# A change to a kernel

A Trainium2 kernel in Tile for eight cores. Each change is traced through the code before it is run; then its result is given, and at the end why.

## The inputs

From the reference program:

~~~python
D_MODEL = 1024
BATCH = 1
SEQ = 512
DEPTH = 2
CHUNK = 128
A_GROUPS = 4
A_GROUP_DIM = 128
A_WIDTH = A_GROUPS * A_GROUP_DIM
DIL_WINDOWS = (128, 512, 2048)
DIL_RATES = (1, 4, 16)
N_DIL = 3
B_HEADS = 8
B_HEAD_DIM = 64
B_WIDTH = B_HEADS * B_HEAD_DIM
ROPE_DIM = B_HEAD_DIM // 4
ROPE_THETA = 500000.0
C_WIDTH = 512
C_KERNEL = 31
D_WIDTH = 512
D_KERNEL = 3
D_FF = -(-8 * D_MODEL // (3 * 256)) * 256
EPS = 1e-6
NEG_INF = -1e30
AB_IN = 2 * A_WIDTH + 3 * N_DIL * B_HEADS * B_HEAD_DIM
AB_OUT = A_WIDTH + B_WIDTH
CD_IN = 2 * C_WIDTH + 3 * D_WIDTH
CD_OUT = C_WIDTH + D_WIDTH
N_AB = (DEPTH + 1) // 2
N_CD = DEPTH // 2
kernel_name = 'hybrid_gmlp_dilattn_conformer_shortconv'
_drawn_inputs = setup_float32
def setup_float32(seed: int = 0) -> dict:
    key = jax.random.key(0)
    ks = jax.random.split(key, 24)
    f32 = jnp.float32
    def nrm(k, shape, scale):
        return jax.random.normal(k, shape, f32) * scale
    def gain(k, shape):
        return 1.0 + 0.05 * jax.random.normal(k, shape, f32)
    return {
        'x': jax.random.normal(ks[0], (BATCH, SEQ, D_MODEL), f32),
        'ab_norm_g': gain(ks[1], (N_AB, D_MODEL)),
        'ab_w_in': nrm(ks[2], (N_AB, D_MODEL, AB_IN), D_MODEL ** -0.5),
        'sgu_norm_g': gain(ks[3], (N_AB, A_WIDTH)),
        'sgu_norm_b': nrm(ks[4], (N_AB, A_WIDTH), 0.02),
        'sgu_w': nrm(ks[5], (N_AB, A_GROUPS, CHUNK, CHUNK), 0.5 * CHUNK ** -0.5),
        'sgu_bias': gain(ks[6], (N_AB, A_GROUPS, CHUNK)),
        'q_norm_g': gain(ks[7], (N_AB, N_DIL, B_HEAD_DIM)),
        'k_norm_g': gain(ks[8], (N_AB, N_DIL, B_HEAD_DIM)),
        'ab_w_out': nrm(ks[9], (N_AB, AB_OUT, D_MODEL), AB_OUT ** -0.5),
        'cd_norm_g': gain(ks[10], (N_CD, D_MODEL)),
        'cd_w_in': nrm(ks[11], (N_CD, D_MODEL, CD_IN), D_MODEL ** -0.5),
        'conv_c_w': nrm(ks[12], (N_CD, C_KERNEL, C_WIDTH), C_KERNEL ** -0.5),
        'conv_c_b': nrm(ks[13], (N_CD, C_WIDTH), 0.02),
        'c_ln_g': gain(ks[14], (N_CD, C_WIDTH)),
        'c_ln_b': nrm(ks[15], (N_CD, C_WIDTH), 0.02),
        'conv_d_w': nrm(ks[16], (N_CD, D_KERNEL, D_WIDTH), D_KERNEL ** -0.5),
        'cd_w_out': nrm(ks[17], (N_CD, CD_OUT, D_MODEL), CD_OUT ** -0.5),
        'ffn_norm_g': gain(ks[18], (DEPTH, D_MODEL)),
        'ffn_w_gate': nrm(ks[19], (DEPTH, D_MODEL, D_FF), D_MODEL ** -0.5),
        'ffn_w_up': nrm(ks[20], (DEPTH, D_MODEL, D_FF), D_MODEL ** -0.5),
        'ffn_w_down': nrm(ks[21], (DEPTH, D_FF, D_MODEL), D_FF ** -0.5),
    }
def setup_float32(seed=0):
    import zlib
    import numpy as np
    out = dict(_drawn_inputs(seed))
    spreads = {}
    factors = {'sgu_norm_g': 5.646,
     'sgu_norm_b': 26.966,
     'q_norm_g': 8.0,
     'k_norm_g': 8.0,
     'conv_c_b': 4.637,
     'c_ln_g': 3.362,
     'c_ln_b': 8.0,
     'sgu_bias': 3.072}
    for name, (base, spread) in spreads.items():
        noise = np.random.default_rng([zlib.crc32(name.encode()), seed]).standard_normal(out[name].shape)
        drawn = base * np.exp(spread * noise) if base else spread * noise
        out[name] = __import__('jax').numpy.asarray(drawn.astype(out[name].dtype))
    for name, factor in factors.items():
        out[name] = (out[name] * factor).astype(out[name].dtype)
    return out
def setup_inputs():
    return {k: jnp.asarray(v).astype(jnp.bfloat16) for k, v in setup_float32(0).items()}
~~~

## The kernel

This version passes the check below. Parts that the changes do not touch are left out, as marked.

~~~python
import numpy as np
import ml_dtypes
import concourse.bass as bass
from concourse import mybir
BF = mybir.dt.bfloat16
F32 = mybir.dt.float32
I32 = mybir.dt.int32
AF = mybir.ActivationFunctionType
ALU = mybir.AluOpType
AX = mybir.AxisListType
A8 = ("core_a", "core_b", "hbm")
A4 = ("core_a", "core_b")
GROUPS = [list(range(8))]
EPS = 1e-6
# ... lines 15 to 22 stand in the diff
        "sgu_norm_b": (None, A8),
        "sgu_w": (None, A4, None, None),
        "sgu_bias": (None, A4, None),
        "ab_w_out": (None, None, A8),
# ... lines 27 to 38 left out
def _tables():
    ident = np.eye(128, dtype=np.float32)
    ones = np.ones((128, 128), np.float32)
# ... lines 42 to 61 left out
    ang = np.arange(S, dtype=np.float32)[:, None] * inv[None, :].astype(np.float32)
# ... lines 63 to 65 left out
    return ident.astype(ml_dtypes.bfloat16), t2, np.ascontiguousarray(tf)
def kernel(tc, ins, outs):
    nc = tc.nc
    out = outs[0]
    pid = nc.partition_id()
    t1np, t2np, tfnp = _tables()
    d1 = nc.inline_tensor(t1np, name="tab1")
    d2 = nc.inline_tensor(t2np, name="tab2")
    d3 = nc.inline_tensor(tfnp, name="tabf")
# ... lines 75 to 87 stand in the diff
        def ld_x(n):
            sp.dma_start(out=xt[n][:], in_=ins["x"][0, 128 * n : 128 * n + 128, :])
        w1 = T("w1", [128, 8, 11, 64])
        src = ins["ab_w_in"][0].rearrange("(k p) (g c) -> p k g c", p=128, g=11)
        def ld_w1k(k):
            sp.dma_start(out=w1[:, k, 2:8, :], in_=src[:, k, 2:8, bass.ds(pid * 64, 64)])
        def ld_w1g(g):
            sp.dma_start(out=w1[:, :, g, :], in_=src[:, :, g, bass.ds(pid * 64, 64)])
        zz = T("zz", [128, 512])
        dve.memset(zz[:], 0.0)
        za = T("za", [1, 1], F32)
        dve.memset(za[:], 0.0)
        ident = T("ident", [128, 128])
        act.dma_start(out=ident[:], in_=d1[:, :])
        tabf = T("tabf", [128, 4, 32], F32)
        act.dma_start(out=tabf[:].rearrange("p a b -> p (a b)"), in_=d3[:, :])
        act.activation(za[:], za[:], AF.Gelu)
# ... lines 105 to 113 left out
        gp.dma_start(out=vr[0:8], in_=ins["ab_norm_g"][0].rearrange("(k p) -> k p", p=128))
# ... lines 115 to 119 left out
        mh = T("mh", [128, 4], F32)
# ... lines 121 to 127 left out
        sp.dma_start(out=tab2[:], in_=d2[:, :])
        ones, tri, half = tab2[:, 0:128], tab2[:, 128:256], tab2[:, 1664:1666]
# ... lines 130 to 132 left out
        sp.dma_start(out=sgw[:], in_=ins["sgu_w"][0, 0])
        lng = T("lng", [128, 64])
        sp.dma_start(out=lng[:], in_=ins["sgu_norm_g"][0:1, :].to_broadcast([128, 64]))
        lnb = T("lnb", [128, 64])
        sp.dma_start(out=lnb[:], in_=ins["sgu_norm_b"][0:1, :].to_broadcast([128, 64]))
# ... lines 138 to 154 left out
        sp.dma_start(
            out=xs[:],
            in_=ins["x"][0].rearrange("(n p) d -> p n d", p=128)[:, :, bass.ds(pid * 128, 128)],
        )
        wo = [T("wo0", [128, 8, 128]), T("wo1", [128, 8, 128])]
        wn = ["ab_w_out", "cd_w_out"]
        def ld_wo(i):
            for h in range(2):
                sp.dma_start(
                    out=wo[i][64 * h : 64 * h + 64],
                    in_=ins[wn[i]][0, 512 * h : 512 * h + 512].rearrange("(r p) c -> p r c", p=64),
                )
        wg = [T(f"wg{l}", [128, 8, 352]) for l in range(2)]
        wu = [T(f"wu{l}", [128, 8, 352]) for l in range(2)]
        wd = [T("wd0", [128, 3, 1024]), None]
        def ld_gu(l, i):
            t, nm = ((wg[l], "ffn_w_gate"), (wu[l], "ffn_w_up"))[i]
            v = ins[nm][l].rearrange("(k p) c -> p k c", p=128)
            for h in range(2):
                sp.dma_start(out=t[:, 4 * h : 4 * h + 4], in_=v[:, 4 * h : 4 * h + 4])
        def ld_down(l):
            v = ins["ffn_w_down"][l]
            sp.dma_start(out=wd[l][:, 0:2], in_=v[0:256].rearrange("(m p) c -> p m c", p=128))
            sp.dma_start(out=wd[l][0:96, 2], in_=v[256:352])
# ... lines 179 to 195 stand in the diff
            ld_wo(1)
        def late_gu(i):
            t = (wg, wu)[i][1]
            hold(t[0:1, 0, 0:1])
            hold(t[0:1, 4, 0:1])
            ld_gu(1, i)
        def late_down():
# ... lines 203 to 216 stand in the diff
            gp.memset(QC[64:128], 0.0)
            gp.memset(CC[:, 0:32], 0.0)
            gp.memset(EE[0:64, :], 0.0)
            gp.memset(EE[64:128, 0:2], 0.0)
            gp.memset(WC[64:128, 0], 0.0)
            gp.memset(WD[0:64], 0.0)
        shared = []
        recv = {}
        def R(name, shape, dt=BF):
            recv[name] = T(name, shape, dt)
# ... lines 227 to 242 stand in the diff
        sems = dict(zip(recv, cc.sems))
        es.enter_context(tc.manual_schedule(engines={E.PE, E.Activation, E.DVE, E.Pool}))
        def bcast(name, in_ap, **kw):
            dst = recv[name]
            inc = cc.remote_dma_broadcast_einops(dst[:], in_ap, remote_sem=sems[name], **kw)
            cc.wait_inc(sems[name], inc, acquire=[dst[:]])
            return dst
        AG = dict(repeat="R p f -> S p R f")
        A2A = dict(rearrange="R p S f -> S p R f")
        def rsqrt(name, a):
            shp = [128, a.shape[-1]]
            y = T(name + "_y", shp, F32)
            t = T(name + "_t", shp, F32)
            dve.tensor_scalar(y[:].bitcast(I32), a.bitcast(I32), -0.5, MAGIC, op0=ALU.mult, op1=ALU.add)
            yield
            for _ in range(2):
                dve.scalar_tensor_tensor(t[:], y[:], -0.5, y[:], op0=ALU.mult, op1=ALU.mult)
                yield
                dve.tensor_tensor(t[:], t[:], a, op=ALU.mult)
                yield
                dve.scalar_tensor_tensor(y[:], t[:], 1.5, y[:], op0=ALU.add, op1=ALU.mult)
                yield
            return y
        def weave(*gens):
            gens = list(gens)
            while gens:
                for g in list(gens):
                    try:
                        next(g)
                    except StopIteration:
                        gens.remove(g)
        def rsq(name, a, dt=F32):
            r = T(name + "_r", [128, 2], dt)
            gp.tensor_tensor(r[:], a, mh[:, 0:2], op=ALU.pow)
            return r
        ss = T("ss", [128, 4], F32)
        r0 = T("r0", [128, 4], F32)
        hT = [T(f"hT{s}", [128, 8, H]) for s in range(2)]
# ... lines 281 to 304 left out
        def xtr(n):
            for j in range(2):
                pt = PS(f"pt{n}{j}", (128, 4, 128))
# ... lines 308 to 361 left out
        def qk_rs(s):
            dve.tensor_scalar(qss[:, s], qss[:, s], 1.0 / 64, EPS, op0=ALU.mult, op1=ALU.add)
            yield
            qrs[s] = yield from rsqrt(f"qrs{s}", qss[:, s])
        def qk_rope(n):
# ... lines 367 to 382 left out
        def qk_T(s):
            pA = PS(f"ptqa{s}", (128, 2, H), BF)
            pB = PS(f"ptqb{s}", (128, 2, H), BF)
# ... lines 386 to 421 left out
        def v12_mm(c0, c1):
            if not pv12:
                pv12.extend(PS(f"pv{s}", (128, 4, 128)) for s in range(2))
            for c in range(c0, c1):
                for k in range(8):
                    for s in range(2):
                        pe.matmul(
                            pv12[s][64 * s : 64 * s + 64, c], hT[s][:, k, c:H:4], w1[:, k, 9:11, :].rearrange("p a b -> p (a b)"),
                            start=(k == 0), stop=(k == 7), tile_position=(0, 64 * s),
                        )
        def v12_ev():
            for s in range(2):
                r = slice(64 * s, 64 * s + 64)
                act.copy(v12[r], pv12[s][r])
        st = T("st", [128, 2, 4], F32)
# ... lines 437 to 439 left out
        xres = T("xres", [128, 512], F32)
        hid = T("hid", [128, 512])
        fv = T("fv", [128, 41], F32)
# ... lines 443 to 462 left out
        gv = {0: fv[:, 1:2], 1: fv[:, 3:4], 2: fv[:, 2:3]}
        cbias, clng, clnb = fv[:, 4:5], fv[:, 5:6], fv[:, 6:7]
# ... lines 465 to 468 left out
        def residual():
            px = PS("px", (128, 512), BF)
            for n in range(4):
                pe.transpose(px[:, 128 * n : 128 * n + 128], xs[:, n, :], ident[:])
            act.copy(xres[:], px[:])
        def moments(name, Sr, dt):
            t = T(name + "_mt", [128, 4], F32)
            dve.tensor_reduce(t[:], Sr[:].rearrange("p r s -> p s r"), AX.X, ALU.add)
            yield
            v = T(name + "_mv", [128, 2], F32)
            dve.tensor_tensor(v[:], t[:, 0:2], t[:, 0:2], op=ALU.mult)
            yield
            dve.tensor_tensor(v[:], t[:, 2:4], v[:], op=ALU.subtract)
            yield
            dve.tensor_scalar(v[:], v[:], 0.0, EPS, op0=ALU.max, op1=ALU.add)
            yield
            return t, rsq(name, v[:], dt)
        sgm, av = {}, {}
        def sgu_mom(s):
            sgm[s] = yield from moments(f"sg{s}", rst[s], F32)
        def sgu_mix(s):
            t, rv = sgm[s]
            vl = T(f"vl{s}", [128, 2, 64])
            for b in range(2):
# ... lines 493 to 511 stand in the diff
        sm = T("sm", [128, 4], F32)
        ri = T("ri", [128, 4], F32)
        PTt = [T(f"PTs{s}", [128, 2, 4, 128]) for s in range(2)]
        ps_sc = {}
        Pt, Dt = {}, {}
        def scores(s, pr):
# ... lines 518 to 524 stand in the diff
            pe.matmul(ps[:, 256:W], ident[:], tab2[:, mo_ + 512 : mo_ + 512 + 2 * nk], start=False, stop=False, **kw)
            for b in (1, 0):
                n = 2 * s + b
                lo = 128 * (n - 1) if n else 0
                for cs in range(2):
                    c = 2 * pr + cs
                    r = 64 * cs + 32 * b
                    pe.matmul(
                        ps[r : r + 32, (0 if n else 128) : 256], QA[:, 128 * n + c : 128 * n + 128 : 4],
                        kz[0][:, lo : 128 * n + 128], start=False, stop=False, tile_position=(0, r), **kw,
                    )
            for g in range(2):
                for cs in range(2):
                    c = 2 * pr + cs
                    r = 64 * cs
                    pe.matmul(
                        ps[r : r + 64, 256 + nk * g : 256 + nk * g + nk], (QA, QC)[g][:, H * s + c : H * s + H : 4],
                        kz[1 + g][:, c : H * (s + 1) : 4], start=False, stop=(g == 1 and cs == 1), tile_position=(0, r), **kw,
                    )
        def softmax(s, pr):
            W = 256 + 128 * (s + 1)
            i = 2 * s + pr
            c = slice(i, i + 1)
            ps = ps_sc[s, pr]
            dve.tensor_reduce(mx[:, c], ps[:, 0:W], AX.X, ALU.max)
            yield
            dve.tensor_scalar(nm_[:, c], mx[:, c], -0.125, None, op0=ALU.mult)
            yield
            P = T(f"P{i}", [128, 512])
            act.activation(P[:, 0:W], ps[:, 0:W], AF.Exp, bias=nm_[:, c], scale=0.125, accum_out=sm[:, c])
            Pt[s, pr] = P
        def sm_diag(s, pr, late=0):
            for _ in range(late):
                yield
            i = 2 * s + pr
            c = slice(i, i + 1)
            dve.reciprocal(ri[:, c], sm[:, c])
            yield
            D = T(f"D{i}", [128, 128])
            dve.tensor_scalar(D[:], ident[:], ri[:, c], None, op0=ALU.mult)
            Dt[s, pr] = D
            yield
# ... lines 567 to 577 stand in the diff
                cp(dst, pt[:])
            else:
                cp(dst[:, 0:2], pt[:, 0:2])
# ... lines 581 to 587 stand in the diff
                first[0] = False
            P = PTt[s]
            for b in range(2):
                n = 2 * s + b
                for j in (0, 1):
# ... lines 593 to 595 left out
                    mm(po[64:128, 128 * b : 128 * b + 128], v0[:, n - 1 + j, :], rhs)
            for pr in range(2):
                for cs in range(2):
                    c = 2 * pr + cs
                    for g in range(2):
                        mm(
# ... lines 602 to 821 stand in the diff
                pe.matmul(w[:], zz[:, 0:128], zz[:], start=True, stop=True)
        fill(13)
        xsq(0)
# ... lines 825 to 836 left out
        fill(3)
# ... lines 838 to 848 left out
        weave(qk_rs(0))
# ... lines 850 to 852 left out
        weave(qk_rope(0), qk_rope(1))
        qk(3)
        v0_mm()
# ... lines 856 to 862 stand in the diff
        qk_sq(1, (1,))
        sgu_w()
# ... lines 865 to 995 stand in the diff
~~~

## The check

Each version is built for the chip and then run in the instruction-level simulator with its race detector on. The run must end, and the outputs must be finite and agree with the reference within bounds. A version can fail by a data race, a semaphore race, a deadlock, NaN or inf, wrong values, a read of memory that it has not written, or a refusal by the build. The simulator fills memory that was never written with NaN and refuses most reads of bytes that still belong to an earlier tile. Tile gives a tile its slot at its first write; tiles of one tag take their slots in the order in which the code first writes them, while other ready work may be reordered; a deadlock over slots is found when the kernel is built.

## Change 1, to the kernel above

~~~diff
--- before.py
+++ after.py
@@ -15,8 +15,39 @@
 NEG = -1e30
 S = 512
 H = 256
+G, N = 4, 128
 MT = [128, 128, 96]
 MAGIC = float(0x5F3759DF)
+ORDER = """
+mo.0.0 bc.1.1 sc.0 mom sc.1 mo.0.0 mom sm.0 pa.0.0 mo.0.1 mom sm.1 mom pa.0.0 pa.0.0 mom sm.1 mo.0.1 sm.1
+pa.0.0 sm.0 bc.0.1 pa.0.0 pa.0.1 pa.0.1 sm.0 sd.1 mix sd.1 mix bc.1.0 pa.0.1 pt.1 tbl up.0.0.0 sd.0 pt.1 sd.0
+pa.0.0 pa.0.1 smm bc.0.0 pt.0 pa.0.0 up.0.0.1 pa.0.1 pt.0 smm pv pa.0.0 sT pa.0.1 pv up.0.1.0 pa.0.1 pa.0.0 sT
+up.0.0.0 h0.3 h0.2 up.0.0.1 up.0.0.2 up.0.0.0 up.0.0.1 up.0.0.0 up.0.0.1 pa.0.1 up.0.1.1 up.0.0.2 pa.0.1
+up.0.0.2 up.0.1.0 mo.0.2 up.0.0.2 up.0.1.0 up.0.1.1 mo.0.3 up.0.1.0 up.0.1.1 mo.0.2 up.0.1.2 pa.0.2 pa.0.2
+up.0.1.1 mo.0.3 pa.0.3 pa.0.3 lwo pa.0.2 pa.0.3 dn.0.1 up.0.1.2 pa.0.2 dn.0.0 pa.0.3 up.0.1.2 pa.0.2 pa.0.3
+dn.0.0 up.0.1.2 dn.0.1 dn.0.0 dn.0.0 dn.0.1 dn.0.1 lgu.0 dn.0.0 up.0.2.0 pa.0.2 dn.0.0 dn.0.1 pa.0.2 pa.0.3
+dn.0.1 up.0.3.0 pa.0.3 lgu.1 pa.0.2 pa.0.3 up.0.2.1 pa.0.2 pa.0.3 up.0.2.0 up.0.3.0 up.0.2.2 up.0.2.0 up.0.2.1
+up.0.3.0 up.0.2.0 up.0.2.1 ldn up.0.3.0 fs.0 up.0.2.1 up.0.2.2 dn.0.2 up.0.2.2 fs.0 fs.1 pa.1.0 pa.1.0
+up.0.2.2 dn.0.2 pa.1.0 fs.1 up.0.3.1 dn.0.2 pa.1.0 pa.1.0 pa.1.1 pa.1.1 dn.0.2 up.0.3.1 up.0.3.1 up.0.3.2
+dn.0.2 up.0.3.1 dn.0.2 pa.1.1 dn.0.3 pa.1.0 up.0.3.2 pa.1.0 cd.0 pa.1.1 up.0.3.2 pa.1.1 up.0.3.2 dn.0.3 pa.1.0
+fs.2 dn.0.3 pa.1.1 dn.0.3 pa.1.1 pa.1.0 fs.2 cd.0 pa.1.2 pa.1.1 pa.1.2 cd.1 cd.0 dn.0.3 pa.1.1 cd.0 dn.0.3
+cd.0 pa.1.2 ce.1 cd.1 cc.0 pa.1.2 cd.1 pa.1.2 ce.1 cd.1 ce.0 cd.1 cc.0 ce.1 cc.0 fs.3 ce.0 cc.0 pa.1.2 cc.1
+ce.0 pa.1.2 fs.3 cc.0 pa.1.3 pa.1.3 cc.0 pa.1.2 pa.1.3 ce.1 cc.1 cd.2 pa.1.3 cc.1 pa.1.3 pa.1.2 ce.1 cc.0 cc.0
+cc.0 cc.1 cc.0 cc.0 ce.0 cd.2 ce.2 cc.1 ce.0 cd.2 cc.1 cc.0 pa.1.3 ce.3 pa.1.3 ce.2 cc.0 ce.2 cd.3 cc.0 cc.1
+cd.2 cc.0 cc.1 cc.0 cd.2 cc.1 cc.0 cc.1 cc.1 cc.2 pa.1.3 cc.1 ce.2 cc.2 cc.2 cc.1 pa.1.3 cc.2 ce.2 mo.1.0 cc.1
+cc.2 ce.3 cc.1 cc.2 cd.3 cc.1 mo.1.0 cc.1 cd.3 ce.3 pa.2.0 pa.2.0 ce.3 cc.2 cd.3 pa.2.0 cc.2 cd.3 pa.2.0 cc.2
+cc.3 ce.3 pa.2.0 cc.2 cc.2 mo.1.1 cc.3 cc.3 cc.2 cc.3 mo.1.1 up.1.0.0 pa.2.0 cc.2 pa.2.1 pa.2.0 cc.3 pa.2.1
+cc.2 cc.3 cc.2 cc.2 pa.2.0 pa.2.1 up.1.0.1 cc.2 pa.2.0 pa.2.1 cc.3 pa.2.1 up.1.0.0 cc.3 up.1.0.2 up.1.0.0 cc.3
+up.1.0.1 cc.3 up.1.0.0 cc.3 up.1.0.1 mo.1.2 up.1.0.1 up.1.0.2 up.1.1.0 pa.2.1 up.1.0.2 mo.1.2 pa.2.1 pa.2.2
+pa.2.2 up.1.0.2 up.1.1.1 pa.2.2 cc.3 up.1.1.2 pa.2.2 cc.3 pa.2.2 cc.3 cc.3 pa.2.1 cc.3 dn.1.0 cc.3 pa.2.1
+dn.1.0 up.1.1.0 up.1.2.0 up.1.1.1 dn.1.0 pa.2.2 up.1.1.2 up.1.1.0 pa.2.2 up.1.1.1 mo.1.3 up.1.1.2 up.1.1.0
+up.1.1.1 pa.2.2 up.1.1.2 dn.1.1 mo.1.3 pa.2.2 pa.2.3 pa.2.3 dn.1.1 up.1.2.0 pa.2.3 up.1.2.1 dn.1.1 pa.2.3
+pa.2.3 up.1.2.0 dn.1.1 up.1.2.0 up.1.2.1 up.1.2.1 up.1.2.2 pa.2.3 dn.1.1 pa.2.3 up.1.2.1 dn.1.1 up.1.3.0
+up.1.2.2 up.1.2.2 pa.2.3 up.1.3.1 up.1.2.2 pa.2.3 up.1.3.0 up.1.3.2 up.1.3.0 up.1.3.1 up.1.3.0 up.1.3.1 dn.1.2
+up.1.3.1 up.1.3.2 dn.1.3 up.1.3.2 dn.1.2 up.1.3.2 dn.1.0 dn.1.2 dn.1.3 dn.1.2 dn.1.0 dn.1.3 dn.1.0 dn.1.3
+dn.1.2 fin.1 dn.1.2 dn.1.3 fin.0 fin.1 dn.1.3 fin.1 fin.0 fin.2 fin.0 fin.3 fin.2 fin.2 fin.1 fin.3 fin.3
+fin.0 fin.2 fin.3
+"""
 def input_shard_spec():
     return {
         "sgu_norm_g": (None, A8),
@@ -75,13 +106,17 @@
     from contextlib import ExitStack
     with ExitStack() as es:
         pool = es.enter_context(tc.sbuf_pool(name="sb", bufs=1))
-        pp = es.enter_context(tc.psum_pool(name="pp", bufs=8))
+        pps = [es.enter_context(tc.psum_pool(name=f"pp{i}", bufs=4)) for i in range(2)]
+        turn = [0]
         def T(name, shape, dt=BF, tag=None):
             return pool.tile(shape, dt, name=name, tag=tag or name)
         def TT(tag, shape, bufs, dt=BF):
             return pool.tile(shape, dt, name=tag, tag=tag, bufs=bufs)
-        def PS(name, shape=(128, 512), dt=F32):
-            return pp.tile(list(shape), dt, name=name, tag="ps")
+        def PS(name, shape=(128, 512), dt=F32, ring=None):
+            if ring is None:
+                ring = turn[0]
+                turn[0] = 1 - ring
+            return pps[ring].tile(list(shape), dt, name=name, tag=f"ps{ring}")
         act, dve, pe, gp, sp = nc.scalar, nc.vector, nc.tensor, nc.gpsimd, nc.sync
         E = mybir.EngineType
         xt = [T(f"xt{n}", [128, 1024]) for n in range(4)]
@@ -179,17 +214,16 @@
         w2 = T("w2", [128, 8, 5, 64])
         def hold(t):
             dve.memset(t, 0.0)
+        def ld_w2():
+            for d0, s0, st, cnt in ((0, 0, 2, 2), (2, 1, 2, 2), (4, 4, 1, 1)):
+                for a in range(cnt):
+                    sp.dma_start(out=w2[:, :, d0 + a], in_=s2[:, :, s0 + st * a, bass.ds(pid * 64, 64)])
+        s2 = ins["cd_w_in"][0].rearrange("(k p) (g c) -> p k g c", p=128, g=5)
         ld_wo(0)
         ld_gu(0, 0)
         ld_gu(0, 1)
-        def late_down0():
-            hold(wd[0][0:1, 0:3, 0:1])
-            ld_down(0)
-        def late_w2():
-            hold(w2[0:1, 0, 0:5, 0:1])
-            for d0, s0, st, cnt in ((0, 0, 2, 2), (2, 1, 2, 2), (4, 4, 1, 1)):
-                for a in range(cnt):
-                    sp.dma_start(out=w2[:, :, d0 + a], in_=s2[:, :, s0 + st * a, bass.ds(pid * 64, 64)])
+        ld_down(0)
+        ld_w2()
         def late_wo1():
             hold(wo[1][0:1, 0, 0:1])
             hold(wo[1][64:65, 0, 0:1])
@@ -203,14 +237,18 @@
             wd[1] = T("wd1", [128, 3, 1024], tag="w1")
             hold(wd[1][0:1, 0:3, 0:1])
             ld_down(1)
-        s2 = ins["cd_w_in"][0].rearrange("(k p) (g c) -> p k g c", p=128, g=5)
         QA, QC = T("QA", [128, 512]), T("QC", [128, 512])
         kz = [T(f"kz{g}", [128, 512]) for g in range(3)]
         CC = T("CC", [128, 544])
         EE = T("EE", [128, 514])
         WC = T("WC", [128, 16, 64])
         WD = T("WD", [128, 3, 64])
+        c512 = T("c512", [128, 1])
+        c0e = T("c0e", [128, 2], F32)
         def zeros():
+            gp.memset(c512[:], 1.0 / 512)
+            gp.memset(c0e[:, 0:1], 0.0)
+            gp.memset(c0e[:, 1:2], EPS / 8)
             gp.memset(kz[0][64:128], 0.0)
             gp.memset(kz[1][0:64], 0.0)
             gp.memset(kz[2][64:128], 0.0)
@@ -227,16 +265,13 @@
             shared.append(recv[name][:])
         for s in range(2):
             R(f"r_st{s}", [128, 8, 4], F32)
-            for nm in ("h0", "x1", "a0", "x2", "h1", "x3", "a1"):
-                if nm != "a1" or s == 0:
-                    R(f"r_{nm}{s}", [128, 8, H])
-            for nm in ("s1", "s2", "s3"):
-                R(f"r_{nm}{s}", [128, 8, 2], F32)
-            R(f"r_cs{s}", [128, 8, 4], F32)
-        R("r_y0", [128, 2, 8, 128])
-        for q in range(2):
-            R(f"r_a11{q}", [128, 8, 128])
-            R(f"r_y1{q}", [128, 1, 8, 128])
+        for g in range(G):
+            for nm in ("h0", "a0", "h1", "a1"):
+                R(f"r_{nm}{g}", [128, 8, N])
+            for nm in ("x1", "x2", "x3"):
+                R(f"r_{nm}{g}", [128, 8, N + 2])
+            R(f"r_cs{g}", [128, 8, 2], F32)
+            R(f"r_y{g}", [128, 1, 8, 128])
         cc = es.enter_context(
             tc.collective(replica_groups=GROUPS, shared_outs=shared, sems=len(shared))
         )
@@ -493,19 +528,22 @@
                 dve.tensor_scalar(
                     vl[:, b], uv[:, 2 * s + b, 64:128], t[:, b : b + 1], rv[:, b : b + 1], op0=ALU.subtract, op1=ALU.mult
                 )
+            yield
             gp.tensor_tensor(vl[:], vl[:], lng[:].unsqueeze(1).to_broadcast([128, 2, 64]), op=ALU.mult)
             gp.tensor_tensor(vl[:], vl[:], lnb[:].unsqueeze(1).to_broadcast([128, 2, 64]), op=ALU.add)
             vls[s] = vl
         vls = {}
         def sgu_mm(s):
-            pm = PS(f"pm{s}", (128, 2, 64))
+            pm = PS(f"pm{s}", (128, 2, 64), ring=1 if s else None)
             pe.matmul(pm[:].rearrange("p a b -> p (a b)"), wT[:], vls[s][:].rearrange("p n c -> p (n c)"), start=True, stop=True)
+            yield
             av[s] = T(f"av{s}", [128, 2, 64])
             dve.scalar_tensor_tensor(av[s][:], pm[:], sgb, uv[:, 2 * s : 2 * s + 2, 0:64], op0=ALU.add, op1=ALU.mult)
         def sgu_T(s):
-            pa = PS(f"pa{s}", (64, H), BF)
+            pa = PS(f"pa{s}", (64, H), BF, ring=1 if s else None)
             for b in range(2):
                 pe.transpose(pa[:, 128 * b : 128 * b + 128], av[s][:, b], ident[:])
+            yield
             act.copy(hid[0:64, H * s : H * s + H], pa[:])
         mx = T("mx", [128, 4], F32)
         nm_ = T("nmx", [128, 4], F32)
@@ -518,7 +556,7 @@
             nk = 64 * (s + 1)
             W = 256 + 2 * nk
             mo_ = 256 + 640 * s
-            ps = PS(f"sc{s}{pr}")
+            ps = PS(f"sc{s}{pr}", ring=1 if s else None)
             ps_sc[s, pr] = ps
             kw = dict(skip_group_check=True)
             pe.matmul(ps[:, 0:256], ident[:], tab2[:, mo_ + 256 * pr : mo_ + 256 * pr + 256], start=True, stop=False, **kw)
@@ -567,11 +605,12 @@
         def ptp(s, pr):
             nk = 64 * (s + 1)
             P, D = Pt[s, pr], Dt[s, pr]
-            pt = PS(f"ptp{s}{pr}", (128, 4, 128))
+            pt = PS(f"ptp{s}{pr}", (128, 4, 128), ring=1 if s else None)
             for j in range(2):
                 pe.matmul(pt[:, j], P[:, 128 * j : 128 * j + 128], D[:], start=True, stop=True)
             for j in range(2):
                 pe.matmul(pt[0:nk, 2 + j], P[:, 256 + nk * j : 256 + nk * j + nk], D[:], start=True, stop=True)
+            yield
             dst = PTt[s][:, pr]
             cp = act.copy if pr == 0 or s == 0 else dve.tensor_copy
             if s:
@@ -581,7 +620,7 @@
                 cp(dst[0:nk, 2:4], pt[0:nk, 2:4])
         def pv(s):
             nk = 64 * (s + 1)
-            po = PS(f"po{s}")
+            po = PS(f"po{s}", ring=1 if s else None)
             first = [True]
             def mm(o, l, r, last=False):
                 pe.matmul(o, l, r, start=first[0], stop=last, skip_group_check=True, tile_position=(0, 64))
@@ -602,220 +641,218 @@
                             po[64:128, c:H:4], v12[0:nk, c, 64 * g : 64 * g + 64], P[0:nk, pr, 2 + g, 64 * cs : 64 * cs + 64],
                             last=(c == 3 and g == 1),
                         )
+            yield
             act.copy(hid[64:128, H * s : H * s + H], po[64:128, 0:H])
-        def build_conv(h):
+        def pub_h0(g):
+            HR[0, g] = bcast(f"r_h0{g}", seg(hid, g), **AG)
+        def build_conv(h, q):
             o, j0, c0 = ((0, 0, 10), (64, 1, 11))[h]
-            nj = 16 - j0
+            j1, j2 = (j0, 8) if q == 0 else (8, 16)
+            nj = j2 - j1
+            c1 = c0 + 2 * (j1 - j0)
             r = slice(o, o + 64)
             dve.tensor_tensor(
-                WC[r, j0:16],
+                WC[r, j1:j2],
                 ident[r, r].unsqueeze(1).to_broadcast([64, nj, 64]),
-                fv[r, c0 : c0 + 2 * nj - 1 : 2].unsqueeze(2).to_broadcast([64, nj, 64]),
+                fv[r, c1 : c1 + 2 * nj - 1 : 2].unsqueeze(2).to_broadcast([64, nj, 64]),
                 op=ALU.mult,
             )
-            if h:
+            if h and q:
                 dve.tensor_tensor(
                     WD[r], ident[r, r].unsqueeze(1).to_broadcast([64, 3, 64]), fv[r, 7:10].unsqueeze(2).to_broadcast([64, 3, 64]), op=ALU.mult
                 )
         x1 = T("x1", [128, 512], F32, tag="xt0")
         x2 = T("x2", [128, 512], F32, tag="xt1")
         x3 = T("x3", [128, 512], BF)
-        X, Rb, HF, RV, HR = {}, {}, {}, {}, {}
-        def seg(t, s):
-            return t[:, H * s : H * s + H]
-        def mix_out(li, s, xin, xout):
-            ps = PS(f"mo{li}{s}", (128, H))
+        X, Rb, HF, RV, HR, BG = {}, {}, {}, {}, {}, {}
+        xs_ = [x1, x2, x3]
+        def seg(t, g):
+            return t[:, N * g : N * g + N]
+        def mo(li, g):
+            xin, xout = ((xres, x1), (x2, x3))[li]
+            ps = PS(f"mo{li}{g}", (128, N), ring=1)
             for r in range(8):
-                pe.matmul(ps[:], wo[li][:, r, :], HR[li, s][:, r, :], start=(r == 0), stop=(r == 7))
-            dve.tensor_tensor(seg(xout, s), ps[:], seg(xin, s), op=ALU.add)
-        sqs = {}
-        def pub_a(j, s, x):
-            sq = TT(f"xq{s}", [128, H], 1)
-            act.activation(sq[:], seg(x, s), AF.Square)
-            xg = TT(f"xg{s}", [128, H], 1)
-            dve.tensor_scalar(xg[:], seg(x, s), gv[j], None, op0=ALU.mult)
-            X[j, s] = bcast(f"r_x{j + 1}{s}", xg[:], **AG)
-            sqs[j, s] = sq
-        def pub_s(j, s):
-            sq = sqs[j, s]
-            ps = PS(f"pst{j}{s}", (128, 2))
-            for n in range(2):
-                pe.matmul(ps[:, n : n + 1], sq[:, 128 * n : 128 * n + 128], ones[:, 0:1], start=True, stop=True)
-            sl = T(f"sl{j}{s}", [128, 2], F32)
-            dve.tensor_scalar(sl[:], ps[:], 1.0 / 1024, EPS / 8, op0=ALU.mult, op1=ALU.add)
-            bcast(f"r_s{j + 1}{s}", sl[:], **AG)
-        def pub_b(j, s):
-            Sr = recv[f"r_s{j + 1}{s}"]
-            m = T(f"ms{j}{s}", [128, 2], F32)
-            dve.tensor_reduce(m[:], Sr[:].rearrange("p r n -> p n r"), AX.X, ALU.add)
-            return rsq(f"rr{j}{s}", m[:], BF)
-        def bc(name, r, M):
-            ps = PS(f"pb{name}", (128, H))
-            for n in range(2):
-                pe.matmul(ps[0:M, 128 * n : 128 * n + 128], r[:, n : n + 1].to_broadcast([128, M]), ident[:], start=True, stop=True)
-            return ps
-        def pub_c(j, s, r):
-            Rb[j, s] = TT(f"Rb{s}", [128, H], 1)
-            ps = bc(f"rb{j}{s}", r, 128)
-            act.copy(Rb[j, s][:], ps[:])
-        up_ps = {}
-        def up_mm(l, s, m, j):
-            M = MT[m]
+                pe.matmul(ps[:], wo[li][:, r, :], HR[li, g][:, r, :], start=(r == 0), stop=(r == 7))
+            yield
+            dve.tensor_tensor(seg(xout, g), ps[:], seg(xin, g), op=ALU.add)
+        def pa(j, g):
+            x = seg(xs_[j], g)
+            sq = TT(f"xq{g}", [128, N], 1)
+            t = TT(f"xg{g}", [128, N + 2], 1)
+            act.activation(sq[:], x, AF.Square)
+            yield
+            dve.tensor_scalar(t[:, 0:N], x, gv[j], None, op0=ALU.mult)
+            yield
+            ps = PS(f"pst{j}{g}", (128, 1), ring=1)
+            pe.matmul(ps[:], sq[:], ones[:, 0:1], start=True, stop=True)
+            yield
+            dve.tensor_scalar(t[:, N : N + 2].bitcast(F32), ps[:], 1.0 / 1024, EPS / 8, op0=ALU.mult, op1=ALU.add)
+            yield
+            X[j, g] = bcast(f"r_x{j + 1}{g}", t[:], **AG)
+            yield
+            m = T(f"ms{j}{g}", [128, 1], F32)
+            dve.tensor_reduce(m[:], X[j, g][:, :, N : N + 2].bitcast(F32).rearrange("p r o -> p o r"), AX.X, ALU.add)
+            yield
+            r = T(f"rr{j}{g}", [128, 1])
+            gp.tensor_tensor(r[:], m[:], mh[:, 0:1], op=ALU.pow)
+            yield
+            pb = PS(f"pbrb{j}{g}", (128, N), ring=1)
+            pe.matmul(pb[:], r[:].to_broadcast([128, 128]), ident[:], start=True, stop=True)
+            yield
+            Rb[j, g] = TT(f"Rb{g}", [128, N], 1)
+            act.copy(Rb[j, g][:], pb[:])
+        def up(l, g, m):
+            M, j = MT[m], 2 * l
             if m == 0:
-                HF[l, s] = TT(f"hf{s}", [128, 3, H], 1)
-            pg, pu = PS(f"pg{l}{s}{m}", (128, H)), PS(f"pu{l}{s}{m}", (128, H))
-            for w, p in ((wg[l], pg), (wu[l], pu)):
+                HF[l, g] = TT(f"hf{g}", [128, 3, N], 1)
+            p = PS(f"up{l}{g}{m}", (128, 2, N), ring=0)
+            for i, w in enumerate((wg[l], wu[l])):
                 for k in range(8):
-                    pe.matmul(p[0:M], w[:, k, 128 * m : 128 * m + M], X[j, s][:, k, :], start=(k == 0), stop=(k == 7))
-            up_ps[l, s, m] = pg, pu
-        def up_ev(l, s, m, j):
-            M = MT[m]
-            pg, pu = up_ps[l, s, m]
-            a = TT("fa", [128, H], 4)
-            b = TT("fb", [128, H], 4)
-            R_ = Rb[j, s]
-            dve.tensor_tensor(a[0:M], pg[0:M], R_[0:M], op=ALU.mult)
-            act.activation(a[0:M], a[0:M], AF.Silu)
-            dve.tensor_tensor(b[0:M], pu[0:M], R_[0:M], op=ALU.mult)
-            dve.tensor_tensor(HF[l, s][0:M, m], a[0:M], b[0:M], op=ALU.mult)
-        def down(l, s, q=None):
-            o, n = (0, H) if q is None else (128 * q, 128)
-            nm = f"{l}{s}" if q is None else f"{l}{s}{q}"
-            if q:
-                snd = T("snd_q", [128, 8, n])
-            else:
-                snd = TT(f"hT{s}", [128, 8, n], 1)
-            pds = {}
-            def part(d, ms):
-                if d not in pds:
-                    pds[d] = PS(f"pd{nm}{d}", (128, n))
+                    pe.matmul(p[0:M, i], w[:, k, 128 * m : 128 * m + M], X[j, g][:, k, 0:N], start=(k == 0), stop=(k == 7))
+            yield
+            t = TT("fab", [128, 2, N], 6)
+            dve.tensor_tensor(t[0:M], p[0:M], Rb[j, g][0:M].unsqueeze(1).to_broadcast([M, 2, N]), op=ALU.mult)
+            yield
+            act.activation(t[0:M, 0], t[0:M, 0], AF.Silu)
+            yield
+            dve.tensor_tensor(HF[l, g][0:M, m], t[0:M, 0], t[0:M, 1], op=ALU.mult)
+        def dn(l, g):
+            snd = TT(f"snd{g}", [128, 8, N], 1)
+            def part(p, d, ms):
                 for m in ms:
                     M = MT[m]
                     pe.matmul(
-                        pds[d][:], wd[l][0:M, m, 128 * d : 128 * d + 128], HF[l, s][0:M, m, o : o + n], start=(m == 0), stop=(m == 2)
+                        p[:, d % 4], wd[l][0:M, m, 128 * d : 128 * d + 128], HF[l, g][0:M, m], start=(m == 0 and d % 4 == 0), stop=(m == 2),
+                        skip_group_check=True,
                     )
-            nf = 0 if q else 4
-            for d in range(nf):
-                part(d, (0, 1))
-            for d in range(8):
-                if d == 4:
-                    yield
-                part(d, (2,) if d < nf else (0, 1, 2))
-                if d % 2 == 0:
-                    act.copy(snd[:, d], pds[d][:])
-                else:
-                    dve.tensor_copy(snd[:, d], pds[d][:])
-            RV[l, s, q] = bcast(f"r_a{nm}", snd[:], **A2A)
-        def ffn_sum(s, xin, xout):
-            ps = PS(f"fs{s}", (128, H))
+            pA = PS(f"pda{l}{g}", (128, 4, N), ring=1)
+            for d in range(4):
+                part(pA, d, (0, 1))
+            yield
+            for d in range(4):
+                part(pA, d, (2,))
+            yield
+            act.copy(snd[:, 0:4], pA[:])
+            yield
+            pB = PS(f"pdb{l}{g}", (128, 4, N), ring=1)
+            for d in range(4, 8):
+                part(pB, d, (0, 1, 2))
+            yield
+            dve.tensor_copy(snd[:, 4:8], pB[:])
+            yield
+            RV[l, g] = bcast(f"r_a{l}{g}", snd[:], **A2A)
+        def fs(g):
+            ps = PS(f"fs{g}", (128, N), ring=1)
             for r in range(8):
-                pe.matmul(ps[:], ident[:], RV[0, s, None][:, r, :], start=(r == 0), stop=(r == 7))
-            dve.tensor_tensor(seg(xout, s), ps[:], seg(xin, s), op=ALU.add)
+                pe.matmul(ps[:], ident[:], RV[0, g][:, r, :], start=(r == 0), stop=(r == 7))
+            yield
+            dve.tensor_tensor(seg(x2, g), ps[:], seg(x1, g), op=ALU.add)
         hid2 = T("hid2", [128, 512])
-        gbt = T("gbt", [128, 512])
-        cps, b2s = {}, {}
-        def cd_mm(s):
-            p1, p2 = (PS(f"c{i}{s}", (128, H)) for i in (1, 2))
-            Xs = X[1, s]
-            for p, c0 in ((p2, 2), (p1, 0)):
+        def cd(g):
+            t0 = N * g
+            p = PS(f"c{g}", (128, 2, N), ring=0)
+            for i, c0 in ((0, 2), (1, 0)):
                 for k in range(8):
-                    pe.matmul(p[:], w2[:, k, c0 : c0 + 2, :].rearrange("p a b -> p (a b)"), Xs[:, k, :], start=(k == 0), stop=(k == 7))
-            cps[s] = [p1, p2, None]
-        def cd_mm2(s):
-            p3 = PS(f"c3{s}", (128, H))
+                    pe.matmul(
+                        p[:, i], w2[:, k, c0 : c0 + 2, :].rearrange("p a b -> p (a b)"), X[1, g][:, k, 0:N], start=(k == 0), stop=(k == 7)
+                    )
+            yield
+            bg = T(f"bg{g}", [128, 2, N])
+            BG[g] = bg
+            dve.tensor_tensor(bg[:], p[:], Rb[1, g][:].unsqueeze(1).to_broadcast([128, 2, N]), op=ALU.mult)
+            yield
+            th = T(f"th{g}", [64, N])
+            act.activation(th[:], bg[0:64, 0], AF.Tanh, scale=0.5)
+            for o, d in ((0, 30), (64, 31)):
+                yield
+                dve.scalar_tensor_tensor(CC[o : o + 64, d + t0 : d + t0 + N], th[:], 1.0, bg[0:64, 1], op0=ALU.add, op1=ALU.mult)
+        def ce(g):
+            t0 = N * g
+            p = PS(f"ce{g}", (128, N), ring=0)
             for k in range(8):
-                pe.matmul(p3[64:128], w2[:, k, 4, :], X[1, s][:, k, :], start=(k == 0), stop=(k == 7), tile_position=(0, 64))
-            cps[s][2] = p3
-        def cd_ev(s):
-            b2 = T(f"b2{s}", [128, H])
-            b2s[s] = b2
-            dve.tensor_tensor(b2[:], cps[s][1][:], Rb[1, s][:], op=ALU.mult)
-            th = T(f"th{s}", [64, H])
-            ths[s] = th
-            act.activation(th[:], b2[0:64], AF.Tanh, scale=0.5)
-        ths = {}
-        def cd_ev1(s):
-            t0, L = H * s, H
-            th = ths[s]
-            dve.tensor_tensor(seg(gbt, s), cps[s][0][:], Rb[1, s][:], op=ALU.mult)
-            for o, d in ((0, 30), (64, 31)):
-                dve.scalar_tensor_tensor(
-                    CC[o : o + 64, d + t0 : d + t0 + L], th[:], 1.0, gbt[0:64, t0 : t0 + L], op0=ALU.add, op1=ALU.mult
-                )
-        def cd_ev2(s):
-            t0, L = H * s, H
-            b3 = T(f"b3{s}", [128, L])
-            dve.tensor_tensor(b3[64:128], cps[s][2][64:128], Rb[1, s][64:128], op=ALU.mult)
-            dve.tensor_tensor(EE[64:128, 2 + t0 : 2 + t0 + L], b3[64:128], b2s[s][64:128], op=ALU.mult)
-        def conv_d(s):
-            t0, L = H * s, H
-            pd_ = PS(f"pdc{s}", (128, H))
+                pe.matmul(p[64:128], w2[:, k, 4, :], X[1, g][:, k, 0:N], start=(k == 0), stop=(k == 7), tile_position=(0, 64))
+            yield
+            b3 = T(f"b3{g}", [128, N])
+            dve.tensor_tensor(b3[64:128], p[64:128], Rb[1, g][64:128], op=ALU.mult)
+            yield
+            dve.tensor_tensor(EE[64:128, 2 + t0 : 2 + t0 + N], b3[64:128], BG[g][64:128, 0], op=ALU.mult)
+            yield
+            pd = PS(f"pdc{g}", (128, N), ring=1)
             for i in range(3):
-                pe.matmul(pd_[64:128], WD[:, i], EE[:, i + t0 : i + t0 + L], start=(i == 0), stop=(i == 2), tile_position=(0, 64))
-            dve.tensor_tensor(hid2[64:128, t0 : t0 + L], pd_[64:128], gbt[64:128, t0 : t0 + L], op=ALU.mult)
-        ccv, pcs_ = {}, {}
-        def conv_c(s):
-            t0 = H * s
-            pc = PS(f"pc{s}", (128, 128))
+                pe.matmul(pd[64:128], WD[:, i], EE[:, i + t0 : i + t0 + N], start=(i == 0), stop=(i == 2), tile_position=(0, 64))
+            yield
+            dve.tensor_tensor(hid2[64:128, t0 : t0 + N], pd[64:128], BG[g][64:128, 1], op=ALU.mult)
+        def cc_(g):
+            t0 = N * g
+            pc = PS(f"pc{g}", (128, 64), ring=1)
             for i in range(16):
                 o = 30 - 2 * i + t0
                 for n in range(2):
                     pe.matmul(
-                        pc[64 * n : 64 * n + 64], WC[:, 15 - i], CC[:, o + 128 * n : o + 128 * n + 128],
+                        pc[64 * n : 64 * n + 64], WC[:, 15 - i], CC[:, o + 64 * n : o + 64 * n + 64],
                         start=(i == 0), stop=(i == 15), tile_position=(0, 64 * n),
                     )
-            c = T(f"cc{s}", [128, 128])
-            sq = T(f"cq{s}", [128, 128])
+            yield
+            c = T(f"cc{g}", [128, 64])
+            sq = T(f"cq{g}", [128, 64])
             act.activation(c[:], pc[:], AF.Identity, bias=cbias)
+            yield
             act.activation(sq[:], pc[:], AF.Square, bias=cbias)
-            ccv[s] = c, sq
-        def conv_st(s):
-            ps = PS(f"pcs{s}", (128, 4))
+            yield
+            ps = PS(f"pcs{g}", (128, 2), ring=1)
+            for j, v in enumerate((c, sq)):
+                for n in range(2):
+                    r = slice(64 * n, 64 * n + 64)
+                    pe.matmul(ps[r, j : j + 1], v[r, :], c512[r, :], start=True, stop=True, tile_position=(64 * n, 64 * n))
+            yield
+            sl = T(f"csl{g}", [128, 2], F32)
+            dve.tensor_tensor(sl[:], ps[:], c0e[:], op=ALU.add)
+            yield
+            Sr = bcast(f"r_cs{g}", sl[:], **AG)
+            yield
+            t = T(f"lt{g}", [128, 2], F32)
+            v = T(f"lv{g}", [128, 1], F32)
+            tb = T(f"lb{g}", [128, 2])
+            dve.tensor_reduce(t[:], Sr[:].rearrange("p r s -> p s r"), AX.X, ALU.add)
+            yield
+            dve.tensor_scalar(v[:], t[:, 0:1], t[:, 0:1], -1.0, op0=ALU.mult, op1=ALU.mult)
+            yield
+            dve.tensor_scalar(v[:], v[:], t[:, 1:2], EPS, op0=ALU.add, op1=ALU.max)
+            yield
+            gp.tensor_tensor(tb[:, 1:2], v[:], mh[:, 0:1], op=ALU.pow)
+            yield
+            dve.tensor_copy(tb[:, 0:1], t[:, 0:1])
+            yield
+            pl = PS(f"pl{g}", (128, 2, 64), ring=1)
             for j in range(2):
-                pe.matmul(ps[:, 2 * j : 2 * j + 2], ccv[s][j][:], half, start=True, stop=True)
-            sl = T(f"csl{s}", [128, 4], F32)
-            dve.tensor_scalar(sl[:], ps[:], 1.0 / 512, None, op0=ALU.mult)
-            bcast(f"r_cs{s}", sl[:], **AG)
-        def cd_ln_a(s):
-            t, r = yield from moments(f"ln{s}", recv[f"r_cs{s}"], BF)
-            tb = T(f"lnb{s}", [128, 2])
-            dve.tensor_copy(tb[:], t[:, 0:2])
-            lnr[s] = tb, r
-        lnr = {}
-        def cd_ln_b(s):
-            ps = [PS(f"pl{i}{s}", (128, 128)) for i in range(2)]
-            for p, v in zip(ps, lnr[s]):
                 for n in range(2):
+                    r = slice(64 * n, 64 * n + 64)
                     pe.matmul(
-                        p[64 * n : 64 * n + 64], v[:, n : n + 1].to_broadcast([128, 64]), ident[:],
-                        start=True, stop=True, tile_position=(0, 64 * n),
+                        pl[r, j], tb[:, j : j + 1].to_broadcast([128, 64]), ident[:, r], start=True, stop=True, tile_position=(0, 64 * n)
                     )
-            a = T(f"la{s}", [128, 128])
-            dve.tensor_tensor(a[:], ccv[s][0][:], ps[0][:], op=ALU.subtract)
-            dve.tensor_tensor(a[:], a[:], ps[1][:], op=ALU.mult)
+            yield
+            a = T(f"la{g}", [128, 64])
+            dve.tensor_tensor(a[:], c[:], pl[:, 0], op=ALU.subtract)
+            yield
+            dve.tensor_tensor(a[:], a[:], pl[:, 1], op=ALU.mult)
             for n in range(2):
                 r = slice(64 * n, 64 * n + 64)
-                t = H * s + 128 * n
-                act.activation(hid2[0:64, t : t + 128], a[r], AF.Silu, scale=clng[r], bias=clnb[r])
-            HR[1, s] = bcast(f"r_h1{s}", seg(hid2, s), **AG)
-        def final(s, q=None):
-            nb = 2 if q is None else 1
-            nm = f"{s}" if q is None else f"{s}{q}"
-            t0 = H * s + 128 * (q or 0)
-            ps = PS(f"fin{nm}", (128, nb, 128))
-            for n in range(nb):
-                t = t0 + 128 * n
-                pe.matmul(ps[:, n], x3[:, t : t + 128], ident[:], start=True, stop=False)
-                for r in range(8):
-                    pe.matmul(ps[:, n], RV[1, s, q][:, r, 128 * n : 128 * n + 128], ident[:], start=False, stop=(r == 7))
-            y = T(f"y{nm}", [128, nb, 128])
+                yield
+                act.activation(hid2[0:64, t0 + 64 * n : t0 + 64 * n + 64], a[r], AF.Silu, scale=clng[r], bias=clnb[r])
+            yield
+            HR[1, g] = bcast(f"r_h1{g}", seg(hid2, g), **AG)
+        def fin(g):
+            ps = PS(f"fin{g}", (128, 1, 128), ring=1)
+            pe.matmul(ps[:, 0], seg(x3, g), ident[:], start=True, stop=False)
+            for r in range(8):
+                pe.matmul(ps[:, 0], RV[1, g][:, r, :], ident[:], start=False, stop=(r == 7))
+            yield
+            y = T(f"y{g}", [128, 1, 128])
             act.copy(y[:], ps[:])
-            return bcast(f"r_y{nm}", y[:], repeat="R p n d -> S p n R d")
-        def store(eng, Y, t0, nb):
-            eng.dma_start(
-                out=out[0, t0 : t0 + 128 * nb, :].rearrange("(n p) d -> p n d", p=128),
-                in_=Y[:].rearrange("p n r d -> p n (r d)"),
-            )
+            yield
+            Y = bcast(f"r_y{g}", y[:], repeat="R p n d -> S p n R d")
+            yield
+            sp.dma_start(out=out[0, N * g : N * g + N, :], in_=Y[:, 0].rearrange("p r d -> p (r d)"))
         def fill(n):
             w = PS("warm")
             for _ in range(n):
@@ -856,7 +893,7 @@
         qk_sq(1, (0,))
         weave(sgu_mom(0))
         qk_T(0)
-        sgu_mix(0)
+        weave(sgu_mix(0))
         uv_mm(1)
         uv_ev(1)
         act.activation(za[:], za[:], AF.Exp)
@@ -865,131 +902,35 @@
         scores(0, 0)
         scores(0, 1)
         weave(softmax(0, 0), softmax(0, 1))
+        v12_mm(0, 4)
+        weave(qk_rs(1), sm_diag(0, 0, 1), sm_diag(0, 1, 3))
         vectors()
-        v12_mm(0, 4)
+        weave(sgu_mm(0))
+        v12_ev()
+        weave(ptp(0, 0), ptp(0, 1))
+        weave(qk_rope(2), qk_rope(3))
+        weave(sgu_T(0))
+        fill(1)
+        weave(pv(0))
+        pub_h0(0)
+        pub_h0(1)
+        fill(1)
         sgu_stats(1)
-        weave(qk_rs(1), sm_diag(0, 0, 1), sm_diag(0, 1, 3))
-        sgu_mm(0)
-        v12_ev()
-        ptp(0, 0)
-        ptp(0, 1)
-        late_down0()
-        weave(qk_rope(2), qk_rope(3))
-        sgu_T(0)
-        pv(0)
-        HR[0, 0] = bcast("r_h00", seg(hid, 0), **AG)
-        weave(sgu_mom(1))
-        fill(1)
         qk_T(1)
-        sgu_mix(1)
         residual()
-        fill(1)
-        scores(1, 0)
-        scores(1, 1)
-        sgu_mm(1)
-        weave(softmax(1, 0), softmax(1, 1))
-        mix_out(0, 0, xres, x1)
-        pub_a(0, 0, x1)
-        sgu_T(1)
-        weave(sm_diag(1, 0), sm_diag(1, 1, 1))
-        fill(2)
-        ptp(1, 0)
-        ptp(1, 1)
-        pub_s(0, 0)
-        pv(1)
-        act.activation(za[:], za[:], AF.Silu)
-        HR[0, 1] = bcast("r_h01", seg(hid, 1), **AG)
-        late_w2()
-        late_wo1()
-        fill(4)
-        up_mm(0, 0, 0, 0)
-        dg = pub_b(0, 0)
-        pub_c(0, 0, dg)
-        up_ev(0, 0, 0, 0)
-        up_mm(0, 0, 1, 0)
-        mix_out(0, 1, xres, x1)
-        pub_a(0, 1, x1)
-        up_ev(0, 0, 1, 0)
-        up_mm(0, 0, 2, 0)
-        pub_s(0, 1)
-        late_gu(0)
-        up_ev(0, 0, 2, 0)
-        weave(down(0, 0))
-        late_gu(1)
-        up_mm(0, 1, 0, 0)
-        dg = pub_b(0, 1)
-        build_conv(0)
-        pub_c(0, 1, dg)
-        up_ev(0, 1, 0, 0)
-        build_conv(1)
-        up_mm(0, 1, 1, 0)
-        up_ev(0, 1, 1, 0)
-        ffn_sum(0, x1, x2)
-        pub_a(1, 0, x2)
-        up_mm(0, 1, 2, 0)
-        pub_s(1, 0)
-        late_down()
-        up_ev(0, 1, 2, 0)
-        dn = down(0, 1)
-        next(dn)
-        dg = pub_b(1, 0)
-        cd_mm(0)
-        pub_c(1, 0, dg)
-        cd_ev(0)
-        cd_ev1(0)
-        weave(dn)
-        cd_mm2(0)
-        cd_ev2(0)
-        conv_c(0)
-        conv_d(0)
-        conv_st(0)
-        ffn_sum(1, x1, x2)
-        pub_a(1, 1, x2)
-        weave(cd_ln_a(0))
-        fill(3)
-        pub_s(1, 1)
-        cd_ln_b(0)
-        cd_mm(1)
-        dg = pub_b(1, 1)
-        pub_c(1, 1, dg)
-        cd_ev(1)
-        cd_ev1(1)
-        cd_mm2(1)
-        cd_ev2(1)
-        mix_out(1, 0, x2, x3)
-        pub_a(2, 0, x3)
-        conv_c(1)
-        conv_d(1)
-        pub_s(2, 0)
-        conv_st(1)
-        fill(4)
-        weave(cd_ln_a(1))
-        up_mm(1, 0, 0, 2)
-        dg = pub_b(2, 0)
-        pub_c(2, 0, dg)
-        cd_ln_b(1)
-        up_ev(1, 0, 0, 2)
-        up_mm(1, 0, 1, 2)
-        up_ev(1, 0, 1, 2)
-        mix_out(1, 1, x2, x3)
-        pub_a(2, 1, x3)
-        up_mm(1, 0, 2, 2)
-        pub_s(2, 1)
-        up_ev(1, 0, 2, 2)
-        weave(down(1, 0))
-        up_mm(1, 1, 0, 2)
-        dg = pub_b(2, 1)
-        pub_c(2, 1, dg)
-        up_ev(1, 1, 0, 2)
-        up_mm(1, 1, 1, 2)
-        up_ev(1, 1, 1, 2)
-        Y0 = final(0)
-        store(sp, Y0, 0, 2)
-        up_mm(1, 1, 2, 2)
-        up_ev(1, 1, 2, 2)
-        weave(down(1, 1, 0))
-        weave(down(1, 1, 1))
-        Y1 = final(1, 0)
-        Y2 = final(1, 1)
-        store(sp, Y1, 256, 1)
-        store(sp, Y2, 384, 1)
+        def one(f, *a):
+            f(*a)
+            yield
+        stages = dict(
+            sc=lambda pr: one(scores, 1, pr), sm=lambda pr: softmax(1, pr), sd=lambda pr: sm_diag(1, pr), pt=lambda pr: ptp(1, pr),
+            mom=lambda: sgu_mom(1), mix=lambda: sgu_mix(1), smm=lambda: sgu_mm(1), sT=lambda: sgu_T(1), pv=lambda: pv(1),
+            h0=lambda g: one(pub_h0, g), tbl=lambda: one(act.activation, za[:], za[:], AF.Silu),
+            bc=lambda h, q: one(build_conv, h, q), lwo=lambda: one(late_wo1), lgu=lambda i: one(late_gu, i), ldn=lambda: one(late_down),
+            mo=mo, pa=pa, up=up, dn=dn, fs=fs, cd=cd, ce=ce, cc=cc_, fin=fin, fill=lambda i: one(fill, 1),
+        )
+        running = {}
+        for key in ORDER.split():
+            if key not in running:
+                nm, *a = key.split(".")
+                running[key] = stages[nm](*map(int, a))
+            next(running[key], None)
~~~

### Trace

1. Hunks in order.
 - `G, N` and the `ORDER` string are added.
 - The PSUM pool `pp` (8 bufs) becomes two rings, `pps`, of 4. `PS` alternates rings unless `ring` is given.
 - `ld_down(0)` and `ld_w2` are issued at once, without `hold`.
 - `c512` and `c0e` are new; `zeros()` fills them.
 - Receive buffers go from two halves to four groups of 128 tokens. `r_x*` rows carry `N + 2` columns and `r_s*` disappear.
 - `sgu_mix`, `sgu_mm`, `sgu_T`, `ptp` and `pv` become generators.
 - `build_conv` is split by `q`.
 - `mo`, `pa`, `up`, `dn`, `fs`, `cd`, `ce`, `cc_` and `fin` replace the old blocks.
 - The tail order is reshuffled and then driven by `ORDER`.

2. Early loads. `wd[0]` and `w2` have their own tags and no earlier writer, so the dropped `hold` lines ordered no data. `s2` is bound above `ld_w2()`. Rows 96..127 of `wd[0][:, 2]` stay unwritten, but `dn` reads `wd[l][0:M, m, ...]` with M=96. Closed.

3. Space. Old receive bytes per partition, without the unchanged `r_st{s}`: 13 × 4096 + 3 × 4096 for the y and a11 buffers + 640 of statistics = 66176. New: 4 × (4 × 2048 + 3 × 2080 + 64 + 2048) = 66176. `snd{g}` takes 8192 and `snd_q` (2048) goes, while `fa`/`fb` at 4096 become `fab` at 3072. Growth is a few KiB; the full total cannot be formed.

4. In-band statistics. Is `t[:, N:N+2].bitcast(F32)` aligned? It starts at byte 256 of a tile. In the receive buffer, row r puts it at 260r + 256, a multiple of 4. `pa` writes columns 0..127 and 128..129 before the `bcast`, so all 130 columns are filled. `pst` gives one sum per token; eight cores of `x/1024 + EPS/8` add to mean plus EPS. `pb` is r broadcast times `ident`, giving r[token] on each row. Closed.

5. Does every key get enough steps before its consumer? `pa` takes 9, `up` 4, `dn` 6, `cd` 5, `ce` 5, `cc` 17, `fin` 4.
 - `pa.0.0` reaches its 9th just before the second `up.0.0.0`, which reads `Rb[0,0]`.
 - `pa.1.0` has its 9th before the second `cd.0`.
 - `cc.0` has its 17th in `cd.2 cc.0 cc.1 cc.0 cd.2 cc.1 cc.0`, before the first `mo.1.0`.
 - `dn.1.3` has its 6th before `fin.3`.
 - `mom` occurs 5 times, `sm.0` and `sm.1` three each, and `mix` twice, before `smm`.
 - `bc` appears with all four argument pairs.
 - Both `pv` and `sT` finish before `h0.3 h0.2`. Closed.

6. Group histories. `ce.1` starts before `ce.0`. Does its convolution read `EE` columns 128, 129 too early? Those are tokens 126, 127 of group 0, written by `ce.0` step 3. In the string, `ce.0` step 3 opens the line whose later entry is `ce.1` step 4, the matmul. Closed by that order. `cd.0` step 5 comes before the first `cc.0`; `cd.1`, `cd.2` and `cd.3` likewise end before `cc.1`, `cc.2`, `cc.3`. `cc_(g)` reads columns t0..t0+157; `cd(g+1)` writes from t0+158. No overlap.

7. `HF` reads. `dn.0.1` step 1 reads m = 0, 1: the fourth `up.0.1.0` and `up.0.1.1` precede it, and the fourth `up.0.1.2` precedes step 2. The same holds for `dn.0.2`, `dn.0.3` and the last, `dn.1.3`, whose `up.1.3.1` step 4 comes two entries earlier.

8. `dn` accumulation. `pA` is 4 × 128 fp32, one whole bank. Only d%4==0, m==0 starts; the Trainium skill's PSUM page says such a start clears the bits of the bank and quadrants written, so d=1..3 overwrite first and accumulate next. No second start follows in that tile. In `up`, i=1 starts after i=0 has stopped, which clears bits and keeps data.

9. Ring slots: can four run out with the reader behind the blocked writer?
 - Ring 1 at the start: `sc.0`, `sc.1`, `mo.0.1`, `pst00` make 4, then `mo` and `sc.1` are read.
 - Middle: fifth-line `dn.0.1`, `dn.0.0`, with one pst at a time, make 3.
 - Conv region: `cc.1`, `pa.1.2` pb, `pa.1.3` pst, `ce.1` pd make 4; the next entries release three. Later `cc.2` pc, `pa.1.3` pb, `cc.1` pl, `ce.2` pd again make 4 and drop before `mo.1.0`.
 - End: `dn.1.2`, `dn.1.3`, `dn.1.0` and one `fin` stay within 4.
 - Ring 0: `up.0.0.0`, `up.0.0.1`, `up.0.1.0` make 3 before the first release.
 The prologue alternates rings; its elided tiles cannot be counted in full.

10. `build_conv`. For h=1, q=1: j1=8, c1=11+14=25, nj=8, columns 25..39. For h=0, q=1: c1=26, last column 40 of 41. `fv` comes from `vectors()`, which still runs before `sgu_mm(0)` and the string.

11. `cd` order. `bg[:, 0]` takes columns 2.. (old `p2`), `bg[:, 1]` columns 0.. (old `p1`). Tanh reads `bg[0:64, 0]`, the gate multiplies `bg[0:64, 1]`, `EE` uses `BG[64:128, 0]` and `hid2` uses `BG[64:128, 1]`: the old pairing.

12. `cc_` statistics. `tile_position=(64 * n, 64 * n)` puts two row tiles in one bank `ps`. Does this collide? The Trainium skill's PSUM page measures that collision for one bank × quadrant; n=0 writes partitions 0..63 and n=1 writes 64..127, so quadrants differ. The same page's vendor quotation is stricter, by bank, so some risk stays. Values: `c` holds channels on partitions, K=64 sums channels, 1/512 is exact in bf16. `c0e` adds EPS/8 to the square only; `max` with EPS matches the old clamp. `c512` and `c0e` are memset in `zeros()`, whose call is in left-out lines that also serve `kz`.

13. Engines. Each new VectorE op has at most one PSUM input; GpSimd `pow` touches SBUF only. Remaining places: `snd{g}`, `xg{g}`, `Rb{g}` are one-slot tags whose second use follows the first's readers in the string. `wd1` takes the `w1` slot after the last `w1` matmul in the prologue.

14. Forecast: no certain fault was found. The riskiest access is the pair of row tiles in `pcs{g}`, closed by the disjoint quadrants of `r = slice(64 * n, 64 * n + 64)`; next is ring occupancy at exactly four, closed by the reads that follow at once.

Verdict before the run: it passes the check (chance of passing: 75 in 100).

### Result

The version produced NaN or inf.

~~~text
concourse.bass_interp.WorkerFailure: Worker process crashed during simulation: 4 (exit code 1), 6 (exit code 1), 7 (exit code 1)
Worker 4 raised bass_rust.NonfiniteError: xg0_865 has 2 nan elements, 0.01201923076923077%
(The other workers' errors are in this exception's `raised`, and on stderr.)
~~~

## Trying a fix

The message counts 2 NaN elements in `xg0_865`; 0.0120192% is 2 of 16640, that is 128 × 130, so the tile is counted as bf16. `pa` fills columns 0..127 with `x` times gain, then writes one fp32 statistic through `t[:, N : N + 2].bitcast(F32)`. The upper half of a finite fp32 is a finite bf16, but the lower half is free mantissa bits; 254 of 65536 patterns read as bf16 NaN, about 0.5 per 128 rows. `bcast` then reads all of `t[:]` as bf16. Step 4 checked alignment and coverage only. A repair must place real bf16 values in both columns and keep precision: a rounded value and its remainder, summed by every receiver. This keeps the single packed send. The other statistics travel in F32 tiles.

~~~diff
--- before.py
+++ after.py
@@ -687,13 +687,17 @@
             pe.matmul(ps[:], sq[:], ones[:, 0:1], start=True, stop=True)
             yield
-            dve.tensor_scalar(t[:, N : N + 2].bitcast(F32), ps[:], 1.0 / 1024, EPS / 8, op0=ALU.mult, op1=ALU.add)
+            v = TT(f"xv{g}", [128, 1], 1, F32)
+            dve.tensor_scalar(v[:], ps[:], 1.0 / 1024, EPS / 8, op0=ALU.mult, op1=ALU.add)
+            dve.tensor_copy(t[:, N : N + 1], v[:])
+            dve.tensor_tensor(t[:, N + 1 : N + 2], v[:], t[:, N : N + 1], op=ALU.subtract)
             yield
             X[j, g] = bcast(f"r_x{j + 1}{g}", t[:], **AG)
             yield
-            m = T(f"ms{j}{g}", [128, 1], F32)
-            dve.tensor_reduce(m[:], X[j, g][:, :, N : N + 2].bitcast(F32).rearrange("p r o -> p o r"), AX.X, ALU.add)
+            m = T(f"ms{j}{g}", [128, 2], F32)
+            dve.tensor_reduce(m[:], X[j, g][:, :, N : N + 2].rearrange("p r o -> p o r"), AX.X, ALU.add)
+            dve.tensor_tensor(m[:, 0:1], m[:, 0:1], m[:, 1:2], op=ALU.add)
             yield
             r = T(f"rr{j}{g}", [128, 1])
-            gp.tensor_tensor(r[:], m[:], mh[:, 0:1], op=ALU.pow)
+            gp.tensor_tensor(r[:], m[:, 0:1], mh[:, 0:1], op=ALU.pow)
             yield
             pb = PS(f"pbrb{j}{g}", (128, N), ring=1)
~~~

Both sent columns now hold finite bf16 numbers, and value plus remainder keeps about 16 bits, far finer than the bf16 `r` made from the sum. No `yield` is added, so `pa` still takes nine steps and `ORDER` holds. Four small `xv{g}` slots cost little space; the full total cannot be formed. The build had succeeded, so slot deadlock is unlikely. The main risk is a fault in the later convolution or final stages that this stop hid. Chance of passing: 80 in 100.

The patched version passed the check.

The run confirms that no access of the packed tile is refused any more and that the outputs stay within bounds; the patched version was not run on a chip. The patch cures the fault as the check defines it: both columns hold bf16 numbers. It gives up the full fp32 statistic and adds VectorE work. "Step 4 checked alignment and coverage only" is false: that step also followed the sum over eight cores and `pb`. "A repair must place real bf16 values in both columns" is too strict: it holds only for a packed send that reads the tile as bf16. A separate F32 tile and receive buffer, as before change 1, would also keep the statistic out of bf16 accesses.

## Why change 1 failed

The simulator judges bytes as elements of the dtype of the tile or access, and the low half of an fp32 number can be a bf16 NaN pattern; the message does not tell tile and access apart. Before the change the statistic had its own F32 tile `sl{j}{s}` and F32 buffer `r_s*`, and `xg{s}` held only bf16 products.

On a chip only the checker objects to the failing version: source and destination share a dtype, so the DMA casts nothing, the matmuls read only `0:N`, and the reduction reads the statistic as F32.

The trace in hindsight. Step 4 went wrong. It took up the right lines, asked "Is `t[:, N:N+2].bitcast(F32)` aligned?", confirmed that all 130 columns are filled and that the sums are right, and closed. It assumed that correct bytes are also acceptable values under the tile's declared dtype. The printed code gave the warning: `TT` and `R` default to `dt=BF`, and the broadcast takes `t[:]` without a bitcast, while the check lists NaN or inf as a failure. Step 14 repeated the miss: it ranked the row tiles in `pcs{g}` and the ring occupancy as the riskiest places, and the access that failed was not among them.

The counts that decide the space, the steps and `build_conv` (steps 3, 5 and 10) hold. Step 9 has two slips that did not cause the failure: the first `dn.0.1` and `dn.0.0` stand in the sixth line of `ORDER`, not the fifth, and the `pst` tiles of `pa.0.2` and `pa.0.3` are both live when `dn.0.1` starts, so "with one pst at a time" is false there. The peak of 3 in those entries still holds. Step 12 left some risk on the two row tiles in `pcs{g}`. The patched version keeps those lines unchanged and passed; that pass settles nothing for the chip, where the case was not run.

To carry over. Where a change packs fp32 values into a bf16 tile by `bitcast`, check the dtype under which every later access, a broadcast included, reads those bytes. The low half of an fp32 number can read as a bf16 NaN in this simulator.
